# A change to a kernel

A Trainium2 kernel in raw Bass. Each change is traced through the code before it is run; then its result is given, and at the end why.

## The inputs

From the reference program:

~~~python
D_MODEL = 1024
BATCH = 1
SEQ = 512
DEPTH = 1
HEAD_DIM = 64
FOX_HEADS = 4
DIFF_HEADS = 4
DIL_HEADS = 8
FOX_W = FOX_HEADS * HEAD_DIM
DIFF_W = DIFF_HEADS * HEAD_DIM
DIL_W = DIL_HEADS * HEAD_DIM
MIX_W = FOX_W + DIFF_W + DIL_W
DIFF_QK_DIM = HEAD_DIM // 2
IN_COLS = 3 * MIX_W + FOX_HEADS
Q_BLOCK = 128
DIL_CONFIGS = ((128, 1), (512, 4), (2048, 16))
MEM_TOKENS = 256
MEM_HEADS = 4
MEM_HEAD_DIM = D_MODEL // MEM_HEADS
D_FF = 2816
CONV_WIDTH = 3
ALPHA = (2 * DEPTH) ** 0.25
BETA = (8 * DEPTH) ** -0.25
LN_EPS = 1e-5
NEG_INF = -1e30
FORGET_BIAS_INIT = 3.0
kernel_name = 'hybrid_fox_diff_dilated_postnorm_decoder'
_drawn_inputs = setup_inputs
def setup_inputs(seed: int = 0) -> dict:
    key = jax.random.key(seed)
    ks = jax.random.split(key, 24)
    f32 = jnp.float32
    nrm = lambda k, shape, scale: jax.random.normal(k, shape, f32) * scale
    gain = lambda k, shape: 1.0 + 0.02 * jax.random.normal(k, shape, f32)
    return {
        'x': jax.random.normal(ks[0], (BATCH, SEQ, D_MODEL), f32),
        'mem': jax.random.normal(ks[1], (BATCH, MEM_TOKENS, D_MODEL), f32),
        'w_in': nrm(ks[2], (DEPTH, D_MODEL, IN_COLS), D_MODEL ** -0.5),
        'b_f': FORGET_BIAS_INIT + nrm(ks[3], (DEPTH, FOX_HEADS), 0.1),
        'lambda_q1': nrm(ks[4], (DEPTH, DIFF_QK_DIM), 0.1),
        'lambda_k1': nrm(ks[5], (DEPTH, DIFF_QK_DIM), 0.1),
        'lambda_q2': nrm(ks[6], (DEPTH, DIFF_QK_DIM), 0.1),
        'lambda_k2': nrm(ks[7], (DEPTH, DIFF_QK_DIM), 0.1),
        'diff_norm_g': gain(ks[8], (DEPTH, HEAD_DIM)),
        'w_o': nrm(ks[9], (DEPTH, MIX_W, D_MODEL), MIX_W ** -0.5 * BETA),
        'ln1_g': gain(ks[10], (DEPTH, D_MODEL)),
        'ln1_b': nrm(ks[11], (DEPTH, D_MODEL), 0.02),
        'w_mq': nrm(ks[12], (DEPTH, D_MODEL, D_MODEL), D_MODEL ** -0.5),
        'w_mkv': nrm(ks[13], (DEPTH, D_MODEL, 2 * D_MODEL), D_MODEL ** -0.5),
        'w_mo': nrm(ks[14], (DEPTH, D_MODEL, D_MODEL), D_MODEL ** -0.5 * BETA),
        'ln2_g': gain(ks[15], (DEPTH, D_MODEL)),
        'ln2_b': nrm(ks[16], (DEPTH, D_MODEL), 0.02),
        'w_up': nrm(ks[17], (DEPTH, D_MODEL, 2 * D_FF), D_MODEL ** -0.5),
        'conv_w': nrm(ks[18], (DEPTH, CONV_WIDTH, 1, 2 * D_FF), CONV_WIDTH ** -0.5),
        'conv_b': nrm(ks[19], (DEPTH, 2 * D_FF), 0.02),
        'w_down': nrm(ks[20], (DEPTH, D_FF, D_MODEL), D_FF ** -0.5 * BETA),
        'ln3_g': gain(ks[21], (DEPTH, D_MODEL)),
        'ln3_b': nrm(ks[22], (DEPTH, D_MODEL), 0.02),
    }
def setup_inputs(seed=0):
    import zlib
    import numpy as np
    out = dict(_drawn_inputs(seed))
    spreads = {}
    factors = {'b_f': 64.0,
     'lambda_q1': 5.396,
     'lambda_k1': 6.806,
     'lambda_q2': 8.0,
     'lambda_k2': 8.0,
     'diff_norm_g': 23.374,
     'ln1_g': 2.785,
     'ln1_b': 2.704,
     'ln2_g': 2.726,
     'ln2_b': 2.734,
     'conv_b': 6.616,
     'ln3_g': 7.534,
     'ln3_b': 7.754}
    for name, (base, spread) in spreads.items():
        noise = np.random.default_rng([zlib.crc32(name.encode()), seed]).standard_normal(out[name].shape)
        drawn = base * np.exp(spread * noise) if base else spread * noise
        out[name] = __import__('jax').numpy.asarray(drawn.astype(out[name].dtype))
    for name, factor in factors.items():
        out[name] = (out[name] * factor).astype(out[name].dtype)
    return out
~~~

## The kernel

This version passes the check below. Parts that the changes do not touch are left out, as marked.

~~~python
from contextlib import ExitStack
import numpy as np
import concourse.bass as bass
from concourse import mybir
F32 = mybir.dt.float32
F32R = mybir.dt.float32r
I32 = mybir.dt.int32
ALU = mybir.AluOpType
ACT = mybir.ActivationFunctionType
AX = mybir.AxisListType
P = 128
SEQ = 512
D = 1024
MEM = 256
HD = 64
FOX, DIFF, DIL = 4, 4, 8
FOX_W, DIFF_W, DIL_W = FOX * HD, DIFF * HD, DIL * HD
HEADS = FOX + DIFF + DIL
D_FF = 2816
MEM_HEADS = 4
TT = SEQ // P
KT = D // P
MT = MEM // P
FT = D_FF // P
UNIT = 2048
HALF = 512
ALPHA = 2.0 ** 0.25
LN_EPS = 1e-5
NEG = -1e30
BIG = 3e38
LAM_INIT = 0.2
N_SLOPES = DIFF + DIL
SLOPES = [float(np.float32(2.0 ** (-8.0 * j / N_SLOPES))) for j in range(1, N_SLOPES + 1)]
DIFF_SLOPES = SLOPES[::N_SLOPES // DIFF]
DIL_SLOPES = [s for j, s in enumerate(SLOPES) if j % (N_SLOPES // DIFF)]
PHASES = [("qk", "fm", 8, 2), ("v", "tm", 4, 4), ("mv", "tm", 4, 2), ("wo", "tm", 4, 4),
# ... lines 37 to 43 left out
N_UNITS = _u
DOWN_KT = [2, 4, 4, 4, 4, 4]
DOWN_K0 = [0, 2, 6, 10, 14, 18]
def chunks_through(phase, n):
    return CHUNK0[phase] + CHUNKS[phase] * n
HEAD_ORDER = [FOX + h for h in range(DIFF)] + list(range(FOX)) + list(range(FOX + DIFF, HEADS))
STEPS = [(hp, i) for hp in range(HEADS) for i in range(TT)]
N_STEPS = len(STEPS)
def is_diff(hp):
    return hp < DIFF
def is_fox(hp):
    return DIFF <= hp < DIFF + FOX
def maps_of(s):
    return [2 * s, 2 * s + 1] if is_diff(STEPS[s][0]) else [DIFF * TT + s]
N_MAPS = maps_of(N_STEPS - 1)[-1] + 1
def bias_item(s):
    hp, i = STEPS[s]
    if is_diff(hp):
        return hp
    if is_fox(hp):
        return DIFF + (hp - DIFF) * TT + i
    return DIFF + FOX * TT + hp - DIFF - FOX
N_ITEMS = bias_item(N_STEPS - 1) + 1
LAST_MAP_OF_ITEM = [max(maps_of(s)[-1] for s in range(N_STEPS) if bias_item(s) == n) for n in range(N_ITEMS)]
HEAD_BLOCKS = TT * (TT + 1) // 2
def prob_place(m):
    s = next(t for t in range(N_STEPS) if m in maps_of(t))
    hp, i = STEPS[s]
    slot = maps_of(s).index(m) if is_diff(hp) else (hp - DIFF) % 2
    before = s - TT if is_diff(hp) or hp == DIFF else s - 2 * TT
    return (slot * HEAD_BLOCKS + i * (i + 1) // 2) * P, before
FILL = 3
FILL_STARTS = [2, 11, 40, 49]
FILL_STEPS = 3 * KT // FILL
AHEAD = 2
PAIR_LAG = 10
TURN_OF_STEP, TURN_OF_PAIR = {}, {}
# ... lines 81 to 84 left out
STEP_OF_TURN = {t: s for s, t in TURN_OF_STEP.items()}
PAIR_OF_TURN = {t: p for p, t in TURN_OF_PAIR.items()}
S_BANKS = [4, 5, 0]
FILL_BANK = 1
T_BANKS = [6, 7]
O_BANKS = [2, 3]
def qk_place(hp, j):
    head = HEAD_ORDER[hp]
    if is_diff(hp):
        h = head - FOX
        return 4 + h // 2, 6 + h // 2, (h % 2) * HD + j * HD // 2, HD // 2
    if is_fox(hp):
        return head // 2, 2 + head // 2, (head % 2) * HD, HD
    g = head - FOX - DIFF
    tile = 8 + 4 * (g // 4) + (g % 4) // 2
    return tile, tile + 2, (g % 2) * HD, HD
def build_layer(nc, x, mem, w_in, b_f, lq1, lk1, lq2, lk2, diff_g, w_o, ln1_g, ln1_b, w_mq, w_mkv,
# ... lines 102 to 105 left out
    def sb(name, shape, dt=F32, stack=ctx):
        return stack.enter_context(nc.sbuf_tensor(name, shape, dt))
    def sem(name):
        return ctx.enter_context(nc.semaphore(name))
    with ctx:
        x_tok = sb("x_tok", [P, TT, D])
        act_hi = sb("act_hi", [P, KT, SEQ], F32R)
        act_lo = sb("act_lo", [P, KT, SEQ], F32R)
# ... lines 114 to 128 left out
        mem_v = sb("mem_v", [P, MT, D], F32, memory_memory)
# ... lines 130 to 152 left out
        xq_t = sb("xq_t", [P, KT, SEQ], F32, cross)
        xp = sb("xp", [P, 4, MEM], F32, cross)
        xp_t = sb("xp_t", [P, 2, MT, SEQ], F32, cross)
        x_neg_max = sb("x_neg_max", [P, MEM_HEADS * TT], F32, cross)
# ... lines 157 to 162 left out
        ps = ctx.enter_context(nc.psum_tensor("ps", [P, 8, HALF], F32))
# ... lines 164 to 167 left out
        def rms_t(p):
            return qk_t[:, 4 + p, :]
# ... lines 170 to 226 left out
        o_lo_done = sem("o_lo_done")
        res_done = [sem(f"res_done{n}") for n in range(3)]
# ... lines 229 to 239 left out
        x_exp_done = sem("x_exp_done")
# ... lines 241 to 244 left out
        xo_hi_done = sem("xo_hi_done")
        xo_lo_done = sem("xo_lo_done")
        tap2_done = sem("tap2_done")
        tap1_done = sem("tap1_done")
        conv_done = sem("conv_done")
# ... lines 250 to 252 left out
        gate_lo_done = sem("gate_lo_done")
# ... lines 254 to 261 left out
        def fm_src(w, c0, n):
            return w[0].rearrange("(k p) c -> p k c", p=P)[:, :, bass.ds(c0, n)]
        def tm_src(w, k0, nk, c0, n):
            return w[0].rearrange("(k p) c -> p k c", p=P)[:, k0:k0 + nk, bass.ds(c0, n)]
        def fm_slot(t, s):
            return t[:, s, :].rearrange("p (k c) -> p k c", k=KT)
        def tm_slot(t, s, nk=4):
            return t[:, s, 0:nk * HALF].rearrange("p (k c) -> p k c", k=nk)
        doubled = [UNIT0["v"], UNIT0["v"] + 1]
        def loaded_value(u):
            return 16 * (u // 2 + 1 + sum(1 for d in doubled if d % 2 == u % 2 and d <= u))
        FQ, FK, FV, FF = 0, FOX_W, 2 * FOX_W, 3 * FOX_W
        DQ = FF + FOX
        DK, DV = DQ + DIFF_W, DQ + 2 * DIFF_W
        CQ = DQ + 3 * DIFF_W
        CK, CV = CQ + DIL_W, CQ + 2 * DIL_W
        block = ctx.enter_context(nc.Block())
        @block.sync
        def _(sp):
            def load(u, dst, src, last_wait=None):
                if u >= 2:
                    sp.wait_ge(split_done, u - 1)
                sp.dma_start(dst, src).then_inc(raw_loaded[u % 2], 16)
            def load_tm_halves(phase, w, c0):
                for h in range(2):
                    for k in range(2):
                        load(UNIT0[phase] + 2 * h + k, tm_slot(raw, k), tm_src(w, 4 * k, 4, c0 + HALF * h, HALF))
            sp.dma_start(x_tok[:, 0, :], x[0, 0:P, :]).then_inc(x_loaded[0], 16)
            for t in range(1, TT):
                sp.dma_start(x_tok[:, t, :], x[0, t * P:(t + 1) * P, :]).then_inc(x_loaded[t], 16)
            for n, c in enumerate([FQ, FK, DQ, DK, CQ, CK, CQ + 256, CK + 256]):
                load(n, fm_slot(raw, n % 2), fm_src(w_in, c, 256))
            for k in range(2):
                load(UNIT0["v"] + k, tm_slot(raw, k)[:, :, 0:FOX_W], tm_src(w_in, 4 * k, 4, FV, FOX_W))
                sp.dma_start(tm_slot(raw, k)[:, :, FOX_W:HALF],
                             tm_src(w_in, 4 * k, 4, DV, DIFF_W)).then_inc(raw_loaded[k], 16)
            for k in range(2):
                load(UNIT0["v"] + 2 + k, tm_slot(raw, k), tm_src(w_in, 4 * k, 4, CV, HALF))
            load_tm_halves("mv", w_mkv, D)
            load_tm_halves("wo", w_o, 0)
            sp.wait_ge(scored, N_MAPS)
            sp.dma_start(side_gain[:, 0, :], ln1_g.to_broadcast([P, D])).then_inc(gains_loaded[0], 16)
            sp.dma_start(side_gain[:, 1, :], ln1_b.to_broadcast([P, D])).then_inc(gains_loaded[0], 16)
            load_tm_halves("mk", w_mkv, 0)
            for n in range(4):
                load(UNIT0["mq"] + n, fm_slot(raw, n % 2), fm_src(w_mq, 256 * n, 256))
            sp.wait_ge(ln_applied[0], TT)
            sp.dma_start(side_gain[:, 0, :], ln2_g.to_broadcast([P, D])).then_inc(gains_loaded[1], 16)
            sp.dma_start(side_gain[:, 1, :], ln2_b.to_broadcast([P, D])).then_inc(gains_loaded[1], 16)
            load_tm_halves("mo", w_mo, 0)
            u0 = UNIT0["up"]
            with sp.Fori(0, FT // 2) as t:
                for s in range(2):
                    sp.wait_ge(split_done, 2 * t + (u0 + s - 1))
                    sp.dma_start(fm_slot(raw, s), fm_src(w_up, 256 * t + s * D_FF, 256)).then_inc(raw_loaded[s], 16)
            u0 = UNIT0["down"]
            with sp.Fori(0, 2) as h:
                for n in range(6):
                    sp.wait_ge(split_done, 6 * h + (u0 + n - 1))
                    sp.dma_start(tm_slot(raw, n % 2, DOWN_KT[n]),
                                 tm_src(w_down, DOWN_K0[n], DOWN_KT[n], HALF * h, HALF)).then_inc(raw_loaded[n % 2], 16)
            sp.wait_ge(gate_lo_done, 2 + FT)
            sp.dma_start(side_gain[:, 0, :], ln3_g.to_broadcast([P, D])).then_inc(gains_loaded[2], 16)
            sp.dma_start(side_gain[:, 1, :], ln3_b.to_broadcast([P, D])).then_inc(gains_loaded[2], 16)
            for t in range(TT):
                sp.wait_ge(ln_applied[2], t + 1)
                sp.dma_start(out[0, t * P:(t + 1) * P, :], x_tok[:, t, :]).then_inc(stored, 16)
            sp.wait_ge(stored, 16 * TT)
        @block.gpsimd
        def _(pool):
# ... lines 332 to 345 left out
            def split(u, s, free_chunks, n=UNIT):
                pool.wait_ge(raw_loaded[s], loaded_value(u))
                if free_chunks is not None:
                    pool.wait_ge(dense_done, free_chunks)
                pool.tensor_scalar(w_hi[:, s, 0:n], raw[:, s, 0:n], 1.0, 0.0, ALU.mult, ALU.add).then_inc(hi_split, 1)
                pool.wait_ge(hi_split, u + 1)
                pool.tensor_tensor(w_lo[:, s, 0:n], raw[:, s, 0:n], w_hi[:, s, 0:n].bitcast(F32),
                                   ALU.subtract).then_inc(split_done, 1)
# ... lines 354 to 357 left out
            def split_units(first, last):
                for u in range(first, last):
                    split(u, u % 2, chunks_to[u - 1] if u >= 2 else None)
# ... lines 361 to 409 left out
            with pool.Fori(0, 2) as h:
                for n in range(6):
# ... lines 412 to 416 left out
                    pool.tensor_scalar(w_hi[:, s, 0:w], raw[:, s, 0:w], 1.0, 0.0, ALU.mult,
                                       ALU.add).then_inc(hi_split, 1)
                    pool.wait_ge(hi_split, rounded)
                    pool.tensor_tensor(w_lo[:, s, 0:w], raw[:, s, 0:w], w_hi[:, s, 0:w].bitcast(F32),
                                       ALU.subtract).then_inc(split_done, 1)
        @block.tensor
        def _(pe):
            PASSES = [(w_hi, act_hi), (w_hi, act_lo), (w_lo, act_hi)]
            def fm_unit(s, done_value, bank, bank_free, act_parts=(act_hi, act_lo), width=SEQ):
                a_hi, a_lo = act_parts
                pe.wait_ge(split_done, done_value)
                for q in range(2):
                    bank_free(q)
                    for k in range(KT):
                        for n, (w, a) in enumerate([(w_hi, a_hi), (w_hi, a_lo), (w_lo, a_hi)]):
                            mm = pe.matmul(ps[:, bank + q, 0:width], fm_slot(w, s)[:, k, q * P:(q + 1) * P],
                                           a[:, k, 0:width], start=(k == 0 and n == 0),
                                           stop=(k == KT - 1 and n == 2))
                    mm.then_inc(dense_done, 1)
            def tm_unit(s, done_value, a_hi, a_lo, k0, nk, first, last, bank_free, tiles):
                pe.wait_ge(split_done, done_value)
                for t in range(tiles):
                    if first:
                        bank_free(t)
                    for k in range(nk):
                        for n, (w, a) in enumerate([(w_hi, a_hi), (w_hi, a_lo), (w_lo, a_hi)]):
                            mm = pe.matmul(ps[:, t, :], a[:, k0 + k, t * P:(t + 1) * P], tm_slot(w, s, nk)[:, k, :],
                                           start=(first and k == 0 and n == 0),
                                           stop=(last and k == nk - 1 and n == 2))
                    mm.then_inc(dense_done, 1)
            def tm_phase(phase, evac, a_hi=act_hi, a_lo=act_lo, tiles=TT):
                pe.sem_inc(evac, tiles)
                with pe.Fori(0, 2) as h:
                    for k in range(2):
                        tm_unit(k, 2 * h + (UNIT0[phase] + k + 1), a_hi, a_lo, 4 * k, 4, k == 0, k == 1,
                                lambda t: pe.wait_ge(evac, tiles * h + (t + 1)), tiles)
            def fm_phase(phase, evac, pairs):
                pe.sem_inc(evac, 4)
                with pe.Fori(0, pairs) as t:
                    for s in range(2):
                        fm_unit(s, 2 * t + (UNIT0[phase] + s + 1), 2 * s,
                                lambda q, s=s: pe.wait_ge(evac, 4 * t + (2 * s + q + 1)))
            pe.wait_ge(ident_made, 1)
            for n in range(2 * TT):
# ... lines 461 to 465 left out
                for k in range(4):
                    mm = pe.transpose(ps[:, 4 + n % 4, k * P:(k + 1) * P],
                                      x_tok[:, t, (4 * g + k) * P:(4 * g + k + 1) * P], ident[:, :])
                mm.then_inc(x_turned, 1)
            pe.wait_ge(x_lo_done, 2 * TT)
            pe.wait_ge(gate_chain, 2)
            for k in range(KT):
                for n, (w, a) in enumerate([(wff_hi, act_hi), (wff_hi, act_lo), (wff_lo, act_hi)]):
                    mm = pe.matmul(ps[0:FOX, 4, :], w[:, k, :], a[:, k, :], start=(k == 0 and n == 0),
                                   stop=(k == KT - 1 and n == 2))
            mm.then_inc(ff_summed, 1)
            fm_phase("qk", qk_evac, 4)
            pe.wait_ge(gate_chain, 6)
# ... lines 479 to 505 left out
            def scores(s):
                hp, i = STEPS[s]
                for j, m in enumerate(maps_of(s)):
                    if m < 2:
                        pe.wait_ge(forget_k_ready, FOX)
                    if m >= len(S_BANKS):
                        pe.wait_ge(scored, m - len(S_BANKS) + 1)
                    tq, tk, r, d = qk_place(hp, j)
                    pe.matmul(ps[:, S_BANKS[m % len(S_BANKS)], 0:(i + 1) * P], qk_t[r:r + d, tq, i * P:(i + 1) * P],
                              qk_t[r:r + d, tk, 0:(i + 1) * P], start=True, stop=True).then_inc(qk_done, 1)
            def turn_bank_free(turn):
                last = turn - 2
                if last in STEP_OF_TURN:
                    pe.wait_ge(prob_t_ready, STEP_OF_TURN[last] + 1)
                elif last in PAIR_OF_TURN:
                    pe.wait_ge(rms_scaled, 2 * PAIR_OF_TURN[last] + 1)
            def turn_probs(s):
                hp, i = STEPS[s]
                turn = TURN_OF_STEP[s]
                turn_bank_free(turn)
                pe.wait_ge(normed, s + 1)
                c, _ = prob_place(maps_of(s)[0])
                for b in range(i + 1):
                    mm = pe.transpose(ps[:, T_BANKS[turn % 2], b * P:(b + 1) * P],
                                      prob[:, c + b * P:c + (b + 1) * P], ident[:, :])
                mm.then_inc(turned, 1)
            def weigh_values(s):
                hp, i = STEPS[s]
                head = HEAD_ORDER[hp]
                pe.wait_ge(prob_t_ready, s + 1)
                if i == 0 and hp % 2 == 0 and hp >= 4:
                    pe.wait_ge(o_lo_done, hp // 2 - 1)
                r = (hp % 2) * HD
                for b in range(i + 1):
                    mm = pe.matmul(ps[r:r + HD, O_BANKS[hp // 2 % 2], i * P:(i + 1) * P],
                                   v_tok[:, b, head * HD:(head + 1) * HD], prob_t[:, s % 2, b * P:(b + 1) * P],
                                   start=(b == 0), stop=(b == i))
                mm.then_inc(pv_done, 1)
            def sum_squares(p):
                turn = TURN_OF_PAIR[p]
                turn_bank_free(turn)
                pe.wait_ge(ones_made, 3)
                pe.wait_ge(squared, p + 1)
                pe.matmul(ps[:, T_BANKS[turn % 2], :], head_ones[:, :], rms_t(p), start=True,
                          stop=True).then_inc(rms_summed, 1)
            def fill(k):
                for n, first in enumerate(FILL_STARTS):
# ... lines 553 to 563 left out
                    if k == first + FILL_STEPS - 1:
                        mm.then_inc(mv_half, 1) if t == 0 else mm.then_inc(dense_done, 2 * CHUNKS["mv"])
            for s in range(AHEAD + 1):
                scores(s)
# ... lines 568 to 577 left out
            def turn_z(n):
                pe.wait_ge(z_ready[n], TT)
                for k in range(KT):
                    if k >= 4:
                        pe.wait_ge([y_by_act, y_by_vec][k % 2][n], k // 2 - 1)
                    for t in range(TT):
                        mm = pe.transpose(ps[:, 4 + k % 4, t * P:(t + 1) * P], x_tok[:, t, k * P:(k + 1) * P],
                                          ident[:, :])
                    mm.then_inc(z_turned[n], 1)
            pe.wait_ge(o_lo_done, HEADS // 2)
            tm_phase("wo", res_done[0])
            pe.wait_ge(res_done[0], 4 + 8)
            tm_phase("mk", mk_evac, mem_hi, mem_lo, MT)
            turn_z(0)
            pe.wait_ge(mk_evac, MT + 4)
            for n in range(4):
                pe.wait_ge([y_by_act, y_by_vec][n % 2][0], n // 2 + 3)
                for f in range(2):
                    for m in range(MT):
                        c = (2 * n + f) * P
                        mm = pe.transpose(ps[:, 4 + n, (2 * f + m) * P:(2 * f + m + 1) * P],
                                          mem_k[:, m, c:c + P], ident[:, :])
                mm.then_inc(mk_turned, 1)
            pe.wait_ge(z_lo_done[0], KT)
            fm_phase("mq", mq_evac, 2)
            def x_scores(c):
                h, i = c // TT, c % TT
                if c == 0:
                    pe.wait_ge(mq_evac, 4 + KT)
                    pe.wait_ge(mk_ready, 4)
                if c >= 2:
                    pe.wait_ge(x_exp_done, c - 1)
                for f in range(2):
                    mm = pe.matmul(ps[:, 4 + c % 2, 0:MEM], xq_t[:, 2 * h + f, i * P:(i + 1) * P],
                                   mem_kt[:, 2 * h + f, :], start=(f == 0), stop=(f == 1))
                mm.then_inc(xs_done, 1)
            def x_turn(c):
                if c % 2 == 0 and c >= 4:
                    pe.wait_ge(xp_t_ready, c // 2 - 1)
                pe.wait_ge(x_scaled, c + 1)
                for m in range(MT):
                    mm = pe.transpose(ps[:, 6 + (c // 2) % 2, ((c % 2) * MT + m) * P:((c % 2) * MT + m + 1) * P],
                                      xp[:, c % 4, m * P:(m + 1) * P], ident[:, :])
                mm.then_inc(xp_turned, 1)
            def x_weigh(h):
                pe.wait_ge(xp_t_ready, 2 * h + 2)
                for f in range(2):
                    if h >= 2:
                        pe.wait_ge(xo_lo_done, 2 * (h - 2) + f + 1)
                    for m in range(MT):
                        c = (2 * h + f) * P
                        mm = pe.matmul(ps[:, 2 * (h % 2) + f, :], mem_v[:, m, c:c + P], xp_t[:, h % 2, m, :],
                                       start=(m == 0), stop=(m == MT - 1))
                    mm.then_inc(xo_done, 1)
            N_X = MEM_HEADS * TT
            x_scores(0)
            x_scores(1)
            for c in range(N_X + 2):
                if c + 2 < N_X:
                    x_scores(c + 2)
                if c < N_X:
                    x_turn(c)
                if c >= TT + 1 and (c - TT - 1) % TT == 0:
                    x_weigh((c - TT - 1) // TT)
            pe.wait_ge(xo_lo_done, KT)
            tm_phase("mo", res_done[1])
            turn_z(1)
            pe.wait_ge(z_lo_done[1], KT)
            pe.wait_ge(res_done[1], 4 + 8)
            fm_phase("up", conv_done, FT // 2)
            pe.wait_ge(conv_done, 4 + 2 * FT)
            pe.wait_ge(gate_lo_done, 2 + FT)
            pe.sem_inc(res_done[2], 4)
            with pe.Fori(0, 2) as h:
                for n in range(6):
                    tm_unit(n % 2, 6 * h + (UNIT0["down"] + n + 1), gate_hi, gate_lo, DOWN_K0[n], DOWN_KT[n],
                            n == 0, n == 5, lambda t: pe.wait_ge(res_done[2], 4 * h + (t + 1)), TT)
        @block.scalar
        def _(act):
            steps = [0]
            def chain(ins):
                steps[0] += 1
                ins.then_inc(act_step, 1)
                act.wait_ge(act_step, steps[0])
            act.dma_start(wff[:, :, :], fm_src(w_in, FF, FOX)).then_inc(gate_w_loaded, 16)
            act.dma_start(bf_col[:, :], b_f.rearrange("a h -> h a")).then_inc(gate_w_loaded, 16)
            for r in range(3):
                act.dma_start(side_rows[0:2 * FT, r, :],
                              conv_w[0, r].rearrange("a (j p) -> (a j) p", p=P)).then_inc(rows_loaded, 16)
            act.dma_start(side_rows[0:2 * FT, 3, :], conv_b[0].rearrange("(j p) -> j p", p=P)).then_inc(rows_loaded, 16)
            for r, v in enumerate([ln1_g, ln1_b, ln2_g, ln2_b]):
                act.dma_start(side_rows[0:KT, 4 + r, :], v[0].rearrange("(j p) -> j p", p=P)).then_inc(rows_loaded, 16)
# ... lines 670 to 712 left out
            def exps(s):
                hp, i = STEPS[s]
                for j, m in enumerate(maps_of(s)):
                    act.wait_ge(scored, m + 1)
                    c, _ = prob_place(m)
                    row = prob[:, c:c + (i + 1) * P]
                    act.activation(row, row, ACT.Exp, bias=neg_max[:, m:m + 1], scale=-1.0,
                                   accum_out=den[:, j, s:s + 1]).then_inc(exp_done, 1)
            def keep_probs(s):
                hp, i = STEPS[s]
                turn = TURN_OF_STEP[s]
                act.wait_ge(turned, s + 1)
                if s >= 2:
                    act.wait_ge(pv_done, s - 1)
                w = (i + 1) * P
                act.activation(prob_t[:, s % 2, 0:w], ps[:, T_BANKS[turn % 2], 0:w], ACT.Copy).then_inc(prob_t_ready, 1)
            def square(p):
                act.wait_ge(pv_done, 8 * (p + 1))
                act.activation(rms_t(p), ps[:, O_BANKS[p % 2], :], ACT.Square).then_inc(squared, 1)
            def find_rms(p):
                act.wait_ge(rms_summed, p + 1)
                act.wait_ge(eps_set, 1)
                act.activation(rms_t(p), ps[:, T_BANKS[TURN_OF_PAIR[p] % 2], :], ACT.Ln, scale=1.0 / HD,
                               bias=eps[:, :]).then_inc(rms_scaled, 1)
                act.wait_ge(rms_scaled, 2 * p + 1)
                act.activation(rms_t(p), rms_t(p), ACT.Exp, scale=-0.5).then_inc(rms_scaled, 1)
            def output_high(p):
                if is_diff(2 * p):
                    act.wait_ge(o_rmsed, p + 1)
                    src = rms_t(p)
                else:
                    act.wait_ge(pv_done, 8 * (p + 1))
                    src = ps[:, O_BANKS[p % 2], :]
                act.activation(act_hi[:, HEAD_ORDER[2 * p] // 2, :], src, ACT.Copy).then_inc(o_hi_done, 1)
# ... lines 747 to 771 left out
            def ln_rstd(n):
                for t in range(TT):
                    act.wait_ge(var_ready[n], t + 1)
                    chain(act.activation(ln_var[:, t:t + 1], mean_var[:, t, 1:2], ACT.Ln, bias=eps[:, :]))
                    act.activation(rstd[:, t:t + 1], ln_var[:, t:t + 1], ACT.Exp, scale=-0.5).then_inc(rstd_ready[n], 1)
            def ln_high(n):
                def apply(k):
                    act.wait_ge(z_turned[n], k + 1)
                    if k >= 4:
                        act.wait_ge(z_lo_done[n], k - 3)
                    act.activation(scratch[:, k % 4, :], ps[:, 4 + k % 4, :], ACT.Identity,
                                   scale=ln_cols[:, 2 * n, k:k + 1], bias=ln_cols[:, 2 * n + 1, k:k + 1])\
                       .then_inc(y_by_act[n], 1)
                apply(0)
                for k in range(KT):
                    if k % 2 == 1 and k + 1 < KT:
                        apply(k + 1)
                    act.wait_ge([y_by_act, y_by_vec][k % 2][n], k // 2 + 1)
                    act.activation(act_hi[:, k, :], scratch[:, k % 4, :], ACT.Copy).then_inc(z_hi_done[n], 1)
            ln_rstd(0)
            for n in range(2 * MT):
                h, t = n // MT, n % MT
                act.wait_ge(dense_done, chunks_through("mk", 2 * h + 1) + t + 1)
                act.activation(mem_k[:, t, HALF * h:HALF * (h + 1)], ps[:, t, :], ACT.Copy).then_inc(mk_evac, 1)
            ln_high(0)
            for n in range(4):
                act.wait_ge(mk_turned, n + 1)
                act.activation(mem_kt[:, 2 * n:2 * n + 2, :], ps[:, 4 + n, :].rearrange("p (f m) -> p f m", f=2),
                               ACT.Copy).then_inc(mk_ready, 1)
            for n in range(KT):
                act.wait_ge(dense_done, CHUNK0["mq"] + n + 1)
                act.activation(xq_t[:, n, :], ps[:, n % 4, :], ACT.Copy, scale=(D // MEM_HEADS) ** -0.5)\
                   .then_inc(mq_evac, 1)
            N_X = MEM_HEADS * TT
            def x_exp(c):
                act.wait_ge(x_maxed, c + 1)
                if c >= 4:
                    act.wait_ge(xp_turned, c - 3)
                act.activation(xp[:, c % 4, :], ps[:, 4 + c % 2, 0:MEM], ACT.Exp, bias=x_neg_max[:, c:c + 1],
                               accum_out=x_den[:, c:c + 1]).then_inc(x_exp_done, 1)
            def x_keep(pair):
                h, i = pair // 2, 2 * (pair % 2)
                act.wait_ge(xp_turned, 2 * pair + 2)
                if h >= 2:
                    act.wait_ge(xo_done, 2 * (h - 1))
                for t in range(2):
                    ins = act.activation(xp_t[:, h % 2, :, (i + t) * P:(i + t + 1) * P],
                                         ps[:, 6 + pair % 2, t * MT * P:(t + 1) * MT * P]
                                         .rearrange("p (m q) -> p m q", m=MT), ACT.Copy)
                ins.then_inc(xp_t_ready, 1)
            def xo_high(h):
                for f in range(2):
                    act.wait_ge(xo_done, 2 * h + f + 1)
                    act.activation(act_hi[:, 2 * h + f, :], ps[:, 2 * (h % 2) + f, :], ACT.Copy).then_inc(xo_hi_done, 1)
            x_exp(0)
            for c in range(N_X + 2):
                if c + 1 < N_X:
                    x_exp(c + 1)
                if c < N_X and c % 2 == 1:
                    x_keep(c // 2)
                if c >= TT + 1 and (c - TT - 1) % TT == 0:
                    xo_high((c - TT - 1) // TT)
            ln_rstd(1)
            ln_high(1)
# ... lines 836 to 838 left out
            with act.Fori(0, FT // 2) as t:
                def tap2(q, tile0):
                    act.wait_ge(dense_done, 4 * t + (CHUNK0["up"] + q + 1))
                    if q < 2:
                        act.wait_ge(gelu_done, 2 * t + (q + 1))
                    else:
                        act.wait_ge(gated, 2 * t + (q - 1))
                    act.wait_ge(cols_ready, 2)
                    act.activation(scratch[:, q, :], ps[:, q, :], ACT.Identity,
                                   scale=conv_cols[:, 2, bass.ds(2 * t + tile0, 1)],
                                   bias=conv_cols[:, 3, bass.ds(2 * t + tile0, 1)]).then_inc(tap2_done, 1)
                tap2(0, 0)
                tap2(1, 1)
                for q in range(2):
                    act.wait_ge(conv_done, 4 * t + (4 + q + 1))
                    act.wait_ge(gated, 2 * t + (q + 1))
                    act.activation(side[:, q, :], scratch[:, q, :], ACT.Gelu_apprx_tanh).then_inc(gelu_done, 1)
# ... lines 856 to 864 left out
        def _(vec):
            steps = [0]
            def chain(ins):
                steps[0] += 1
                ins.then_inc(vec_step, 1)
                vec.wait_ge(vec_step, steps[0])
            def sub_hi(dst, src, hi):
                return vec.tensor_tensor(dst, src, hi.bitcast(F32), ALU.subtract)
# ... lines 873 to 887 left out
            def mask_chain(ins):
                masks[0] += 1
                ins.then_inc(mask_step, 1)
                vec.wait_ge(mask_step, masks[0])
# ... lines 892 to 950 left out
            def mix(s):
                hp, i = STEPS[s]
                m0, m1 = maps_of(s)
                w = (i + 1) * P
                vec.wait_ge(exp_done, m1 + 1)
                chain(vec.reciprocal(mix_s[:, 0, s:s + 1], den[:, 1, s:s + 1]))
                chain(vec.scalar_tensor_tensor(mix_s[:, 1, s:s + 1], den[:, 0, s:s + 1], mix_s[:, 0, s:s + 1],
                                               lam_s[:, 5:6], ALU.mult, ALU.mult))
                c0, c1 = prob_place(m0)[0], prob_place(m1)[0]
                vec.scalar_tensor_tensor(prob[:, c0:c0 + w], prob[:, c1:c1 + w], mix_s[:, 1, s:s + 1],
                                         prob[:, c0:c0 + w], ALU.mult, ALU.add).then_inc(mixed, 1)
            def norm(s):
                hp, i = STEPS[s]
                c, _ = prob_place(maps_of(s)[0])
                row = prob[:, c:c + (i + 1) * P]
                vec.wait_ge(mixed, s + 1) if is_diff(hp) else vec.wait_ge(exp_done, maps_of(s)[0] + 1)
                chain(vec.reciprocal(den[:, 0, s:s + 1], den[:, 0, s:s + 1]))
                vec.tensor_scalar(row, row, den[:, 0, s:s + 1], None, ALU.mult).then_inc(normed, 1)
            def scale_pair(p):
                vec.wait_ge(rms_scaled, 2 * p + 2)
                vec.scalar_tensor_tensor(rms_t(p), ps[:, O_BANKS[p % 2], :], diff_gain[:, :], rms_t(p),
                                         ALU.mult, ALU.mult).then_inc(o_rmsed, 1)
            def output_low(p):
                src = rms_t(p) if is_diff(2 * p) else ps[:, O_BANKS[p % 2], :]
                kt = HEAD_ORDER[2 * p] // 2
                vec.wait_ge(o_hi_done, p + 1)
                sub_hi(act_lo[:, kt, :], src, act_hi[:, kt, :]).then_inc(o_lo_done, 1)
            for s in range(AHEAD):
                score(s)
# ... lines 980 to 987 left out
                    scale_pair((k - PAIR_LAG) // 8)
                if k % 8 == (PAIR_LAG + 2) % 8 and (k - PAIR_LAG) // 8 in TURN_OF_PAIR:
                    output_low((k - PAIR_LAG) // 8)
                if k % 8 == 1 and k >= 9 and not is_diff(2 * ((k - 1) // 8 - 1)):
                    output_low((k - 1) // 8 - 1)
            output_low(HEADS // 2 - 1)
            def add_residual(n, phase, units, h, t, inside):
                x_half = x_tok[:, t, HALF * h:HALF * (h + 1)]
                vec.wait_ge(dense_done, chunks_through(phase, units * h + units - 1) + t + 1)
                vec.scalar_tensor_tensor(x_half, x_half, ALPHA, ps[:, t, :], ALU.mult, ALU.add).then_inc(res_done[n], 1)
                vec.wait_ge(res_done[n], TT + TT * h + t + 1)
                chain(vec.bn_stats(stats[:, t, h, :], x_half))
            def find_var(n, t):
                vec.bn_aggr(mean_var[:, t, :], stats[:, t, :, :].rearrange("p a b -> p (a b)")).then_inc(var_ready[n], 1)
            def layer_norm(n, phase):
                for t in range(TT):
                    add_residual(n, phase, 2, 0, t, 0)
                def normalise(t):
                    vec.wait_ge(rstd_ready[n], t + 1)
                    vec.tensor_scalar(x_tok[:, t, :], x_tok[:, t, :], mean_var[:, t, 0:1], rstd[:, t:t + 1],
                                      ALU.subtract, ALU.mult).then_inc(z_ready[n], 1)
                for t in range(TT):
                    add_residual(n, phase, 2, 1, t, 0)
                    find_var(n, t)
                    if t >= 1:
                        normalise(t - 1)
                normalise(TT - 1)
                def apply(k):
                    vec.wait_ge(z_turned[n], k + 1)
                    if k >= 4:
                        vec.wait_ge(z_lo_done[n], k - 3)
                    vec.tensor_scalar(scratch[:, k % 4, :], ps[:, 4 + k % 4, :], ln_cols[:, 2 * n, k:k + 1],
                                      ln_cols[:, 2 * n + 1, k:k + 1], ALU.mult, ALU.add).then_inc(y_by_vec[n], 1)
                apply(1)
                for k in range(KT):
                    if k % 2 == 0 and 2 <= k:
                        apply(k + 1)
                    vec.wait_ge(z_hi_done[n], k + 1)
                    sub_hi(act_lo[:, k, :], scratch[:, k % 4, :], act_hi[:, k, :]).then_inc(z_lo_done[n], 1)
                vec.wait_ge(gains_loaded[n], 32)
                for t in range(TT):
                    chain(vec.tensor_tensor(x_tok[:, t, :], x_tok[:, t, :], side_gain[:, 0, :], ALU.mult))
                    vec.tensor_tensor(x_tok[:, t, :], x_tok[:, t, :], side_gain[:, 1, :], ALU.add)\
                       .then_inc(ln_applied[n], 1)
            layer_norm(0, "wo")
            N_X = MEM_HEADS * TT
            def x_max(c):
                vec.wait_ge(xs_done, c + 1)
                vec.tensor_reduce(x_neg_max[:, c:c + 1], ps[:, 4 + c % 2, 0:MEM], AX.X, ALU.max,
                                  negate=True).then_inc(x_maxed, 1)
            def x_scale(c):
                vec.wait_ge(x_exp_done, c + 1)
                chain(vec.reciprocal(x_rden[:, c:c + 1], x_den[:, c:c + 1]))
                vec.tensor_scalar(xp[:, c % 4, :], xp[:, c % 4, :], x_rden[:, c:c + 1], None, ALU.mult)\
                   .then_inc(x_scaled, 1)
            x_max(0)
            for c in range(N_X + 2):
                if c + 1 < N_X:
                    x_max(c + 1)
                if c < N_X:
                    x_scale(c)
                if c >= TT + 1 and (c - TT - 1) % TT == 0:
                    h = (c - TT - 1) // TT
                    for f in range(2):
                        vec.wait_ge(xo_hi_done, 2 * h + f + 1)
                        sub_hi(act_lo[:, 2 * h + f, :], ps[:, 2 * (h % 2) + f, :], act_hi[:, 2 * h + f, :])\
                           .then_inc(xo_lo_done, 1)
            layer_norm(1, "mo")
            vec.wait_ge(ln_applied[1], TT)
            vec.sem_inc(gate_lo_done, 2)
            with vec.Fori(0, FT // 2) as t:
                def older_taps(q, tile0):
                    vec.wait_ge(tap2_done, 4 * t + (q + 1))
                    vec.scalar_tensor_tensor(scratch[:, q, 1:SEQ], ps[:, q, 0:SEQ - 1],
                                             conv_cols[:, 1, bass.ds(2 * t + tile0, 1)], scratch[:, q, 1:SEQ],
                                             ALU.mult, ALU.add).then_inc(tap1_done, 1)
                    vec.wait_ge(tap1_done, 4 * t + (q + 1))
                    vec.scalar_tensor_tensor(scratch[:, q, 2:SEQ], ps[:, q, 0:SEQ - 2],
                                             conv_cols[:, 0, bass.ds(2 * t + tile0, 1)], scratch[:, q, 2:SEQ],
                                             ALU.mult, ALU.add).then_inc(conv_done, 1)
                for q, tile0 in enumerate([0, 1, FT, FT + 1]):
                    older_taps(q, tile0)
                for q in range(2):
                    vec.wait_ge(gelu_done, 2 * t + (2 + q + 1))
                    vec.wait_ge(conv_done, 4 * t + (4 + q + 3))
                    vec.wait_ge(gate_lo_done, 2 * t + (q + 1))
                    vec.tensor_tensor(side[:, 2 + q, :], side[:, q, :], scratch[:, 2 + q, :], ALU.mult)\
                       .then_inc(gated, 1)
                for q in range(2):
                    vec.wait_ge(gate_hi_done, 2 * t + (q + 1))
                    tile = bass.ds(2 * t + q, 1)
                    vec.tensor_tensor(gate_lo[:, tile, :].rearrange("p a b -> p (a b)"), side[:, 2 + q, :],
                                      gate_hi[:, tile, :].rearrange("p a b -> p (a b)").bitcast(F32),
                                      ALU.subtract).then_inc(gate_lo_done, 1)
            for t in range(TT):
                add_residual(2, "down", 6, 0, t, 0)
            vec.wait_ge(gains_loaded[2], 32)
            for t in range(TT):
                add_residual(2, "down", 6, 1, t, 0)
                find_var(2, t)
                vec.wait_ge(var_ready[2], t + 1)
                chain(vec.scalar_tensor_tensor(x_tok[:, t, :], x_tok[:, t, :], mean_var[:, t, 0:1],
                                               side_gain[:, 0, :], ALU.subtract, ALU.mult))
                vec.wait_ge(rstd_ready[2], t + 1)
                vec.scalar_tensor_tensor(x_tok[:, t, :], x_tok[:, t, :], rstd[:, t:t + 1], side_gain[:, 1, :],
                                         ALU.mult, ALU.add).then_inc(ln_applied[2], 1)
_INS = ["x", "mem", "w_in", "b_f", "lambda_q1", "lambda_k1", "lambda_q2", "lambda_k2", "diff_norm_g", "w_o",
        "ln1_g", "ln1_b", "w_mq", "w_mkv", "w_mo", "ln2_g", "ln2_b", "w_up", "conv_w", "conv_b", "w_down",
        "ln3_g", "ln3_b"]
_OUTS = [((1, SEQ, D), "float32")]
def kernel(**inputs):
# ... lines 1099 to 1104 left out
    for name in _INS:
        a = _np.ascontiguousarray(inputs[name])
        arrays[f"in_{name}_dram"] = a
        args.append(nc.dram_tensor(f"in_{name}_dram", a.shape, _mybir.dt.from_np(a.dtype), kind="ExternalInput").ap())
    for i, (shape, dtype) in enumerate(_OUTS):
        dt = _mybir.dt.from_np(_np.dtype(dtype))
        args.append(nc.dram_tensor(f"out_{i}_dram", shape, dt, kind="ExternalOutput").ap())
# ... lines 1112 to 1115 left out
~~~

## The check

Each version is built for the chip and then run in the instruction-level simulator with its race detector on. The run must end, and the outputs must be finite and agree with the reference within bounds. A version can fail by a data race, a semaphore race, a deadlock, NaN or inf, wrong values, a read of memory that it has not written, or a refusal by the build. The simulator fills memory that was never written with NaN and refuses most reads of bytes that still belong to an earlier tile.

## Change 1, to the kernel above

~~~diff
--- before.py
+++ after.py
@@ -88,6 +88,8 @@
 FILL_BANK = 1
 T_BANKS = [6, 7]
 O_BANKS = [2, 3]
+X_S_BANKS = [4, 5, 2, 3]
+X_AHEAD = 2
 def qk_place(hp, j):
     head = HEAD_ORDER[hp]
     if is_diff(hp):
@@ -433,23 +435,28 @@
                                            a[:, k, 0:width], start=(k == 0 and n == 0),
                                            stop=(k == KT - 1 and n == 2))
                     mm.then_inc(dense_done, 1)
-            def tm_unit(s, done_value, a_hi, a_lo, k0, nk, first, last, bank_free, tiles):
+            def tm_unit(s, done_value, a_hi, a_lo, k0, nk, first, last, bank_free, tiles, bank=0):
                 pe.wait_ge(split_done, done_value)
                 for t in range(tiles):
                     if first:
                         bank_free(t)
                     for k in range(nk):
                         for n, (w, a) in enumerate([(w_hi, a_hi), (w_hi, a_lo), (w_lo, a_hi)]):
-                            mm = pe.matmul(ps[:, t, :], a[:, k0 + k, t * P:(t + 1) * P], tm_slot(w, s, nk)[:, k, :],
+                            out_bank = ps[:, bass.ds(bank + t, 1), :].rearrange("p a b -> p (a b)")
+                            mm = pe.matmul(out_bank, a[:, k0 + k, t * P:(t + 1) * P], tm_slot(w, s, nk)[:, k, :],
                                            start=(first and k == 0 and n == 0),
                                            stop=(last and k == nk - 1 and n == 2))
                     mm.then_inc(dense_done, 1)
-            def tm_phase(phase, evac, a_hi=act_hi, a_lo=act_lo, tiles=TT):
+            def tm_phase(phase, evac, a_hi=act_hi, a_lo=act_lo, tiles=TT, before_last_tile=lambda: None):
                 pe.sem_inc(evac, tiles)
                 with pe.Fori(0, 2) as h:
                     for k in range(2):
+                        def bank_free(t):
+                            if t == tiles - 1:
+                                before_last_tile()
+                            pe.wait_ge(evac, tiles * h + (t + 1))
                         tm_unit(k, 2 * h + (UNIT0[phase] + k + 1), a_hi, a_lo, 4 * k, 4, k == 0, k == 1,
-                                lambda t: pe.wait_ge(evac, tiles * h + (t + 1)), tiles)
+                                bank_free, tiles)
             def fm_phase(phase, evac, pairs):
                 pe.sem_inc(evac, 4)
                 with pe.Fori(0, pairs) as t:
@@ -584,8 +591,8 @@
                         mm = pe.transpose(ps[:, 4 + k % 4, t * P:(t + 1) * P], x_tok[:, t, k * P:(k + 1) * P],
                                           ident[:, :])
                     mm.then_inc(z_turned[n], 1)
-            pe.wait_ge(o_lo_done, HEADS // 2)
-            tm_phase("wo", res_done[0])
+            pe.wait_ge(o_lo_done, HEADS // 2 - 1)
+            tm_phase("wo", res_done[0], before_last_tile=lambda: pe.wait_ge(o_lo_done, HEADS // 2))
             pe.wait_ge(res_done[0], 4 + 8)
             tm_phase("mk", mk_evac, mem_hi, mem_lo, MT)
             turn_z(0)
@@ -605,10 +612,10 @@
                 if c == 0:
                     pe.wait_ge(mq_evac, 4 + KT)
                     pe.wait_ge(mk_ready, 4)
-                if c >= 2:
-                    pe.wait_ge(x_exp_done, c - 1)
+                if c >= 4:
+                    pe.wait_ge(x_exp_done, c - 3)
                 for f in range(2):
-                    mm = pe.matmul(ps[:, 4 + c % 2, 0:MEM], xq_t[:, 2 * h + f, i * P:(i + 1) * P],
+                    mm = pe.matmul(ps[:, X_S_BANKS[c % 4], 0:MEM], xq_t[:, 2 * h + f, i * P:(i + 1) * P],
                                    mem_kt[:, 2 * h + f, :], start=(f == 0), stop=(f == 1))
                 mm.then_inc(xs_done, 1)
             def x_turn(c):
@@ -622,19 +629,19 @@
             def x_weigh(h):
                 pe.wait_ge(xp_t_ready, 2 * h + 2)
                 for f in range(2):
-                    if h >= 2:
-                        pe.wait_ge(xo_lo_done, 2 * (h - 2) + f + 1)
+                    if h >= 1:
+                        pe.wait_ge(xo_lo_done, 2 * (h - 1) + f + 1)
                     for m in range(MT):
                         c = (2 * h + f) * P
-                        mm = pe.matmul(ps[:, 2 * (h % 2) + f, :], mem_v[:, m, c:c + P], xp_t[:, h % 2, m, :],
+                        mm = pe.matmul(ps[:, f, :], mem_v[:, m, c:c + P], xp_t[:, h % 2, m, :],
                                        start=(m == 0), stop=(m == MT - 1))
                     mm.then_inc(xo_done, 1)
             N_X = MEM_HEADS * TT
-            x_scores(0)
-            x_scores(1)
+            for c in range(X_AHEAD + 1):
+                x_scores(c)
             for c in range(N_X + 2):
-                if c + 2 < N_X:
-                    x_scores(c + 2)
+                if c + X_AHEAD + 1 < N_X:
+                    x_scores(c + X_AHEAD + 1)
                 if c < N_X:
                     x_turn(c)
                 if c >= TT + 1 and (c - TT - 1) % TT == 0:
@@ -645,13 +652,12 @@
             pe.wait_ge(z_lo_done[1], KT)
             pe.wait_ge(res_done[1], 4 + 8)
             fm_phase("up", conv_done, FT // 2)
-            pe.wait_ge(conv_done, 4 + 2 * FT)
-            pe.wait_ge(gate_lo_done, 2 + FT)
-            pe.sem_inc(res_done[2], 4)
             with pe.Fori(0, 2) as h:
                 for n in range(6):
+                    pe.wait_ge(gate_lo_done, 2 + DOWN_K0[n] + DOWN_KT[n])
                     tm_unit(n % 2, 6 * h + (UNIT0["down"] + n + 1), gate_hi, gate_lo, DOWN_K0[n], DOWN_KT[n],
-                            n == 0, n == 5, lambda t: pe.wait_ge(res_done[2], 4 * h + (t + 1)), TT)
+                            n == 0, n == 5, lambda t: pe.wait_ge(conv_done, (2 * FT) * h + (4 + t)), TT,
+                            4 - 4 * h)
         @block.scalar
         def _(act):
             steps = [0]
@@ -807,7 +813,7 @@
                 act.wait_ge(x_maxed, c + 1)
                 if c >= 4:
                     act.wait_ge(xp_turned, c - 3)
-                act.activation(xp[:, c % 4, :], ps[:, 4 + c % 2, 0:MEM], ACT.Exp, bias=x_neg_max[:, c:c + 1],
+                act.activation(xp[:, c % 4, :], ps[:, X_S_BANKS[c % 4], 0:MEM], ACT.Exp, bias=x_neg_max[:, c:c + 1],
                                accum_out=x_den[:, c:c + 1]).then_inc(x_exp_done, 1)
             def x_keep(pair):
                 h, i = pair // 2, 2 * (pair % 2)
@@ -822,11 +828,12 @@
             def xo_high(h):
                 for f in range(2):
                     act.wait_ge(xo_done, 2 * h + f + 1)
-                    act.activation(act_hi[:, 2 * h + f, :], ps[:, 2 * (h % 2) + f, :], ACT.Copy).then_inc(xo_hi_done, 1)
-            x_exp(0)
+                    act.activation(act_hi[:, 2 * h + f, :], ps[:, f, :], ACT.Copy).then_inc(xo_hi_done, 1)
+            for c in range(X_AHEAD):
+                x_exp(c)
             for c in range(N_X + 2):
-                if c + 1 < N_X:
-                    x_exp(c + 1)
+                if c + X_AHEAD < N_X:
+                    x_exp(c + X_AHEAD)
                 if c < N_X and c % 2 == 1:
                     x_keep(c // 2)
                 if c >= TT + 1 and (c - TT - 1) % TT == 0:
@@ -991,23 +998,24 @@
                 if k % 8 == 1 and k >= 9 and not is_diff(2 * ((k - 1) // 8 - 1)):
                     output_low((k - 1) // 8 - 1)
             output_low(HEADS // 2 - 1)
-            def add_residual(n, phase, units, h, t, inside):
+            def add_residual(n, phase, units, h, t, bank=0):
                 x_half = x_tok[:, t, HALF * h:HALF * (h + 1)]
                 vec.wait_ge(dense_done, chunks_through(phase, units * h + units - 1) + t + 1)
-                vec.scalar_tensor_tensor(x_half, x_half, ALPHA, ps[:, t, :], ALU.mult, ALU.add).then_inc(res_done[n], 1)
-                vec.wait_ge(res_done[n], TT + TT * h + t + 1)
+                vec.scalar_tensor_tensor(x_half, x_half, ALPHA, ps[:, bank + t, :], ALU.mult, ALU.add).then_inc(res_done[n], 1)
+                credits = TT if n < 2 else 0
+                vec.wait_ge(res_done[n], credits + TT * h + t + 1)
                 chain(vec.bn_stats(stats[:, t, h, :], x_half))
             def find_var(n, t):
                 vec.bn_aggr(mean_var[:, t, :], stats[:, t, :, :].rearrange("p a b -> p (a b)")).then_inc(var_ready[n], 1)
             def layer_norm(n, phase):
                 for t in range(TT):
-                    add_residual(n, phase, 2, 0, t, 0)
+                    add_residual(n, phase, 2, 0, t)
                 def normalise(t):
                     vec.wait_ge(rstd_ready[n], t + 1)
                     vec.tensor_scalar(x_tok[:, t, :], x_tok[:, t, :], mean_var[:, t, 0:1], rstd[:, t:t + 1],
                                       ALU.subtract, ALU.mult).then_inc(z_ready[n], 1)
                 for t in range(TT):
-                    add_residual(n, phase, 2, 1, t, 0)
+                    add_residual(n, phase, 2, 1, t)
                     find_var(n, t)
                     if t >= 1:
                         normalise(t - 1)
@@ -1033,24 +1041,25 @@
             N_X = MEM_HEADS * TT
             def x_max(c):
                 vec.wait_ge(xs_done, c + 1)
-                vec.tensor_reduce(x_neg_max[:, c:c + 1], ps[:, 4 + c % 2, 0:MEM], AX.X, ALU.max,
+                vec.tensor_reduce(x_neg_max[:, c:c + 1], ps[:, X_S_BANKS[c % 4], 0:MEM], AX.X, ALU.max,
                                   negate=True).then_inc(x_maxed, 1)
             def x_scale(c):
                 vec.wait_ge(x_exp_done, c + 1)
                 chain(vec.reciprocal(x_rden[:, c:c + 1], x_den[:, c:c + 1]))
                 vec.tensor_scalar(xp[:, c % 4, :], xp[:, c % 4, :], x_rden[:, c:c + 1], None, ALU.mult)\
                    .then_inc(x_scaled, 1)
-            x_max(0)
+            for c in range(X_AHEAD):
+                x_max(c)
             for c in range(N_X + 2):
-                if c + 1 < N_X:
-                    x_max(c + 1)
+                if c + X_AHEAD < N_X:
+                    x_max(c + X_AHEAD)
                 if c < N_X:
                     x_scale(c)
                 if c >= TT + 1 and (c - TT - 1) % TT == 0:
                     h = (c - TT - 1) // TT
                     for f in range(2):
                         vec.wait_ge(xo_hi_done, 2 * h + f + 1)
-                        sub_hi(act_lo[:, 2 * h + f, :], ps[:, 2 * (h % 2) + f, :], act_hi[:, 2 * h + f, :])\
+                        sub_hi(act_lo[:, 2 * h + f, :], ps[:, f, :], act_hi[:, 2 * h + f, :])\
                            .then_inc(xo_lo_done, 1)
             layer_norm(1, "mo")
             vec.wait_ge(ln_applied[1], TT)
@@ -1080,10 +1089,10 @@
                                       gate_hi[:, tile, :].rearrange("p a b -> p (a b)").bitcast(F32),
                                       ALU.subtract).then_inc(gate_lo_done, 1)
             for t in range(TT):
-                add_residual(2, "down", 6, 0, t, 0)
+                add_residual(2, "down", 6, 0, t, 4)
             vec.wait_ge(gains_loaded[2], 32)
             for t in range(TT):
-                add_residual(2, "down", 6, 1, t, 0)
+                add_residual(2, "down", 6, 1, t)
                 find_var(2, t)
                 vec.wait_ge(var_ready[2], t + 1)
                 chain(vec.scalar_tensor_tensor(x_tok[:, t, :], x_tok[:, t, :], mean_var[:, t, 0:1],
~~~

### Trace

1. The diff, hunk by hunk.
 - Constants: `X_S_BANKS = [4, 5, 2, 3]`, `X_AHEAD = 2`.
 - `tm_unit`: gains `bank`; the output becomes `ps[:, bass.ds(bank + t, 1), :]`.
 - `tm_phase`: gains `before_last_tile`, called in `bank_free`.
 - "wo": the first wait on `o_lo_done` goes from 8 to 7; the wait for 8 moves to tile 3.
 - `x_scores`: four banks, waiting on `x_exp_done` at c - 3.
 - `x_weigh`: banks 0 and 1 only, waiting on `xo_lo_done` of h - 1. Score prologue of three.
 - Down on the tensor queue: three waits or increments removed; waits on `gate_lo_done` per unit, `conv_done` per tile, bank `4 - 4 * h`.
 - Scalar: `x_exp` reads `X_S_BANKS`, `xo_high` reads bank f, `x_exp` runs two ahead.
 - Vector: `add_residual` takes a bank and `credits`; `x_max` and `sub_hi` take the new banks; the down calls use bank 4, then 0.

2. `tm_unit` output. With `bank=0`, tile t gives bank t as before, one [128, 512] fp32 region of 2 KiB, the one bank a matmul may target by the Trainium skill's PSUM page. For down, h=0 gives banks 4..7 and h=1 gives 0..3. `gate_lo[:, tile, :].rearrange("p a b -> p (a b)")` uses the same form on the vector queue. The Trainium skill does not say how the builder treats a register-held output bank on a matmul; nothing printed contradicts it.

3. "wo" start. Could tile 0, 1 or 2 overwrite a bank still read? Bank 2 holds pair 6 (`O_BANKS[6 % 2]`), whose last reader is `output_low(6)`, giving `o_lo_done` 7: closed by the wait for 7. Bank 3 holds pair 7; tile 3 waits for 8.
 Bank 0 is a score bank. N_MAPS is 80, and the last map on bank 0 is m=77 (77 % 3 = 2), step 61. The last `weigh_values` waits for `prob_t_ready` 64, which follows `turned`, `normed`, `exp_done` and `scored` of that step. Closed as far as the printed part of the chain reaches; `score` is partly left out.
 Bank 1 is `FILL_BANK`. The last fill ends at k = 49 + 7 = 56, well before the last step. Its evacuation lines are left out, so nothing is claimed about them.

4. "wo" operands. Does an early tile read the activation of pair 7? `HEAD_ORDER[14] // 2` is 7, so pair 7 fills `act_hi[:, 7, :]`. The first unit reads k 0..3 and reaches its tile 3 before the second unit (k 4..7) begins. The wait for 8 therefore precedes every read of tile 7. For "mk", tiles is 2 and the callback does nothing. The closure is called within its own trip, so late binding does no harm.

5. Cross-attention banks. `x_scores(0)` waits for `mq_evac` 12 (4 credits + 8), so banks 0..3 are read out, and for `mk_ready` 4, so banks 4..7 are. For c=4, bank 4 is reused from c=0 after `x_exp_done` 1. For c=15, bank 3 is reused from c=11 after `x_exp_done` 12. The reduction in `x_max(c - 4)` precedes `x_exp(c - 4)` through `x_maxed`. `x_weigh` takes 0 and 1, `x_turn` takes 6 and 7: no overlap with 2..5.

6. `x_weigh` reuse. At h=1, f=0 the wait is `xo_lo_done` 1 and at f=1 it is 2, which are the two subtractions of h=0. At h=3 they are 5 and 6. `xo_hi` of h - 1 comes before the matching subtraction, so both readers are covered.

7. Can the deeper cross-attention pipeline lock? At trip c the tensor queue issues `x_scores(c + 3)`, needing exp c - 1; the scalar queue issued that in trip c - 3. `x_turn(c)` needs `x_scale(c)`, which follows `x_max(c + 2)` on the vector queue, needing scores c + 2, issued in tensor trip c - 1. `x_exp(c + 2)` needs the turn of c - 2 for its `xp` slot. At c=9 `x_weigh(1)` needs `xo_lo_done` 2, from vector trip 5, which needs `xo_high(0)` in scalar trip 5; that follows `x_exp(7)`, needing `xp_turned` 4, from tensor trip 3. Every dependency points backwards. The last `x_weigh(3)` is at c=17, inside N_X + 2 = 18 trips. No cycle here.

8. "mo" after the new banks. Banks 2 and 3 last hold scores 14 and 15. The tensor queue waited for `x_scaled` 16 in `x_turn(15)`, which follows `x_exp_done` 16. Closed.

9. Down, operands. The waits are `2 + DOWN_K0[n] + DOWN_KT[n]`: 4, 8, 12, 16, 20, 24. `gate_lo_done` has 2 credits plus 22 subtractions, total 24. Tile j is counted at 2 + j + 1, and its subtraction follows `gate_hi_done`, so both operands are written before they are read. At h=1 all these are already met.

10. Down, residual counts. The credit of 4 on `res_done[2]` is removed and `credits` is 0 for n=2: vector waits are 1..4 and 5..8 against its own eight increments. The vector reads bank 4 + t for h=0 and t for h=1, matching the writes in step 2.

11. Down, bank freeing: `pe.wait_ge(conv_done, (2 * FT) * h + (4 + t))`. Total of `conv_done`: `fm_phase("up", conv_done, FT // 2)` adds 4 on the tensor queue. The vector queue's `older_taps` adds 1 for each of four q per trip, over 11 trips: 44. Sum 48. The removed `pe.wait_ge(conv_done, 4 + 2 * FT)` was also 48, and the vector's own last wait, 4 * 10 + 4 + 1 + 3, is 48.
 At h=0 the waits are 4, 5, 6, 7, already met: the last "up" wait was 4 * 10 + 4 = 44. Banks 4..7 were last read for `z_turned[1]` data, finished before `z_lo_done[1]` reached KT.
 At h=1 the waits are 44 + 4 + t: 48, 49, 50, 51. Tile 0 needs 48 and goes. Tile 1 needs 49.

12. Does anything else raise `conv_done`? No printed line does: the scalar and tensor queues only wait on it, apart from the credit. Parts of the scalar block (836 to 838, 856 to 864) are left out. An extra increment during the loop would upset the per-trip waits `4 * t + (4 + q + 1)` and `4 * t + (2 * s + q + 1)`, which count exactly four per trip from a credit of 4. The last read of bank t by `older_taps` is counted at 45 + t, so 48 + t asks for three more than exist. Tile 1 of the second half stays blocked.

13. Consequence. Unit n=0 at h=1 stops after tile 0, so `dense_done` falls short. The vector queue waits in `add_residual(2, "down", 6, 1, 0)` for the last unit's first chunk, `ln_applied[2]` never moves, and the sync queue waits at its first output store.

14. Weighing. Banks and operands in "wo" and cross-attention are ordered by the lines above, apart from the unprinted evacuation of bank 1. The register-held bank is a smaller, unsettled risk at build. The unreachable `conv_done` value of 49 is met on every schedule, before any output is stored. The forecast is a hang in the second half of the down projection.

Verdict before the run: it deadlocks (chance of passing: 4 in 100).

### Result

The version deadlocked.

~~~text
DeadlockException: Deadlock detected!
simulate(): machine quiescent with 17 timeline(s) still parked — deadlock:
  core 0 I-3750: parked on SemWait { wait: SyncWait { sync_type: semaphore, id: 167, ant_name: Some("var_ready2"), wait_mode: sem_ge_imm, wait_value: Some(1), wait_reg: None }, receive_overhead_ns: 8 }
  core 0 I-4951: parked on SemWait { wait: SyncWait { sync_type: semaphore, id: 113, ant_name: Some("gains_loaded2"), wait_mode: sem_ge_imm, wait_value: Some(32), wait_reg: None }, receive_overhead_ns: 11 }
  core 0 I-5019: parked on SemWait { wait: SyncWait { sync_type: semaphore, id: 120, ant_name: Some("split_done"), wait_mode: sem_ge_reg, wait_value: None, wait_reg: Some("SP_tmp_190") }, receive_overhead_ns: 0 }
  core 0 I-5041: parked on SemWait { wait: SyncWait { sync_type: semaphore, id: 197, ant_name: Some("conv_done"), wait_mode: sem_ge_reg, wait_value: None, wait_reg: Some("PE_tmp_2610") }, receive_overhead_ns: 12 }
[cut]
~~~

## Trying a fix

Step 11 found this fault. The message parks a register wait on `conv_done` and the vector queue on `gains_loaded2` 32, past its four first-half residuals, so the tensor queue is stuck at h=1: tile 1 wants 49 of 48. A repair must ask 45 + t for bank t.

~~~diff
--- before.py
+++ after.py
@@ -657,5 +657,5 @@
                     pe.wait_ge(gate_lo_done, 2 + DOWN_K0[n] + DOWN_KT[n])
                     tm_unit(n % 2, 6 * h + (UNIT0["down"] + n + 1), gate_hi, gate_lo, DOWN_K0[n], DOWN_KT[n],
-                            n == 0, n == 5, lambda t: pe.wait_ge(conv_done, (2 * FT) * h + (4 + t)), TT,
+                            n == 0, n == 5, lambda t: pe.wait_ge(conv_done, (2 * FT) * h + (t + 1)), TT,
                             4 - 4 * h)
         @block.scalar
~~~

At h=1 the waits become 45, 46, 47 and 48, each the increment after the last `older_taps` read of that bank, and the total is 48. At h=0 they are 1 to 4, already met, and banks 4 to 7 are free by then. The new risk is a fault the hang hid in the second half: banks 0 to 3, the final normalisation or the stores. The printed counts there agree, so a pass is likely. Chance of passing: 91 in 100.

The patched version passed the check.

The run confirms the cause and that the hang hid no second fault in the second half or the stores; the patched version was not run on a chip. The patch cures the fault: in the second half the wait for bank t asks for 45 + t, the count of that bank's last `older_taps` read, and all four values can be reached. The try's "must ask 45 + t" is too strict: any value from 45 + t to 48 would do. It would cost nothing here, because the tensor queue waits for `gate_lo_done` 24 in the first half, and the vector queue gets there only after its own wait for `conv_done` 48. It gives up no overlap and no part of the change, and no other printed wait needs mending. Hunks never tested alone are not proven singly.

## Why change 1 failed

The deciding rule comes from the code: a wait above a semaphore's credits plus all its increments never ends. The Trainium skill's page on debugging hangs lists unsatisfiable semaphore waits as a cause, so a chip would hang too (not run). Before the change, one wait for `4 + 2 * FT` held the whole down phase behind the last convolution, and the waits on `res_done[2]`, met by four credits and then by the first-half residuals, freed its tiles.

The trace in hindsight. The forecast was right. Step 11 and the count of increments in step 12 decided it, and both hold.

Step 12 is false in one clause, "so 48 + t asks for three more than exist". The value 48 + t is three more than the 45 + t that bank t needs, but 48 increments and credits exist. It asks for t more than exist, so tile 0 passes and tile 1 is one short.

Step 13 is false in two places. "The vector queue waits in `add_residual(2, "down", 6, 1, 0)`": it is parked earlier, on `gains_loaded2`, because the `side_gain` loads stand after the stalled down loads. "the sync queue waits at its first output store": it is parked on `split_done`, still in the down loads.

The runs settle step 2's doubt: the register-held output bank was built and ran, and the patched version passed with it. Step 3's unprinted evacuation of bank 1, and the left-out part of `score`, raised no complaint, and the patched version keeps that hunk. Step 12 partly rested on left-out scalar lines; that the patched version passes agrees with its count.

To carry over. When a wait is added or its value changed, compare its largest value with any credits plus all increments that can come without it. Where the wait frees a bank, ask for at least the count of that bank's last reader, unless another wait already orders the two.
